# A change to a kernel

A Trainium2 kernel in raw Bass for eight cores. Each change is traced through the code before it is run; then its result is given, and at the end why.

## The inputs

From the reference program:

~~~python
D_MODEL = 1024
BATCH = 1
SEQ = 1024
DEPTH = 1
N_MEM = 256
EPS = 1e-5
Q_BLOCK = 128
NEG = -1e30
DIFF_HEADS = 8
DIFF_HD = 64
DIFF_W = DIFF_HEADS * 2 * DIFF_HD
DIL_GROUPS = ((128, 1), (512, 4), (2048, 16))
DIL_HEADS = 4
DIL_HD = 128
DIL_W = len(DIL_GROUPS) * DIL_HEADS * DIL_HD
DIL_OUT = DIL_HEADS * DIL_HD
X_HEADS = 4
X_HD = D_MODEL // X_HEADS
D_FF = 2816
CONV_W = 3
IN_SIZES = (DIFF_W, DIFF_W, DIFF_W, DIL_W, DIL_W, DIL_W, 2 * D_MODEL)
N_IN = sum(IN_SIZES)
SPLIT_POINTS = tuple(sum(IN_SIZES[:i + 1]) for i in range(len(IN_SIZES) - 1))
kernel_name = "hybrid_diff_dilated_gated_block"
_drawn_inputs = setup_inputs
def setup_inputs(seed: int = 0) -> dict:
    key = jax.random.key(seed)
    ks = jax.random.split(key, 24)
    f32 = jnp.float32
    def w(k, fan_in, fan_out):
        return jax.random.normal(k, (DEPTH, fan_in, fan_out), f32) * fan_in ** -0.5
    def gain(k, shape):
        return 1.0 + 0.02 * jax.random.normal(k, shape, f32)
    return {
        "x": jax.random.normal(ks[0], (BATCH, SEQ, D_MODEL), f32),
        "mem": jax.random.normal(ks[1], (BATCH, N_MEM, D_MODEL), f32),
        "mix_norm_g": gain(ks[2], (DEPTH, D_MODEL)),
        "w_in": w(ks[3], D_MODEL, N_IN),
        "b_gate": 0.02 * jax.random.normal(ks[4], (DEPTH, 2 * D_MODEL), f32),
        "lam_q1": 0.1 * jax.random.normal(ks[5], (DEPTH, DIFF_HD), f32),
        "lam_k1": 0.1 * jax.random.normal(ks[6], (DEPTH, DIFF_HD), f32),
        "lam_q2": 0.1 * jax.random.normal(ks[7], (DEPTH, DIFF_HD), f32),
        "lam_k2": 0.1 * jax.random.normal(ks[8], (DEPTH, DIFF_HD), f32),
        "diff_subln_g": gain(ks[9], (DEPTH, 2 * DIFF_HD)),
        "w_branch_diff": w(ks[10], DIFF_W, D_MODEL),
        "w_branch_dil": w(ks[11], DIL_OUT, D_MODEL),
        "w_out": w(ks[12], D_MODEL, D_MODEL),
        "cross_norm_g": gain(ks[13], (DEPTH, D_MODEL)),
        "mem_norm_g": gain(ks[14], (DEPTH, D_MODEL)),
        "w_cq": w(ks[15], D_MODEL, D_MODEL),
        "w_ckv": w(ks[16], D_MODEL, 2 * D_MODEL),
        "w_co": w(ks[17], D_MODEL, D_MODEL),
        "ffn_norm_g": gain(ks[18], (DEPTH, D_MODEL)),
        "w_up": w(ks[19], D_MODEL, 2 * D_FF),
        "conv_w": jax.random.normal(ks[20], (DEPTH, CONV_W, D_FF), f32) * CONV_W ** -0.5,
        "conv_b": 0.02 * jax.random.normal(ks[21], (DEPTH, D_FF), f32),
        "w_down": w(ks[22], D_FF, D_MODEL),
        "final_norm_g": gain(ks[23], (D_MODEL,)),
    }
def setup_inputs(seed=0):
    import zlib
    import numpy as np
    out = dict(_drawn_inputs(seed))
    spreads = {}
    factors = {'mix_norm_g': 3.422,
     'b_gate': 8.0,
     'lam_q1': 8.0,
     'lam_k2': 3.228,
     'diff_subln_g': 5.628,
     'cross_norm_g': 8.0,
     'mem_norm_g': 8.0,
     'ffn_norm_g': 3.913,
     'conv_b': 5.384,
     'final_norm_g': 2.907}
    for name, (base, spread) in spreads.items():
        noise = np.random.default_rng([zlib.crc32(name.encode()), seed]).standard_normal(out[name].shape)
        drawn = base * np.exp(spread * noise) if base else spread * noise
        out[name] = __import__('jax').numpy.asarray(drawn.astype(out[name].dtype))
    for name, factor in factors.items():
        out[name] = (out[name] * factor).astype(out[name].dtype)
    return out
~~~

## The kernel

This version passes the check below. Parts that the changes do not touch are left out, as marked.

~~~python
import math
from contextlib import ExitStack
import numpy as np
import concourse.bass as bass
from concourse import mybir
ALU = mybir.AluOpType
ACT = mybir.ActivationFunctionType
AX_X = mybir.AxisListType.X
F32 = mybir.dt.float32
F32R = mybir.dt.float32r
CORES = 8
P = 128
D = 1024
S = 1024
MEM = 256
EPS = 1e-5
NK = D // P
HALF = 512
OWN = S // CORES
HALO = 2
Q = HALO + OWN
POS_Q = S - Q
POS_OWN = S - OWN
NB = S // P
# ... lines 25 to 27 left out
X_H = 4
FF_T = 2816 // P
# ... lines 30 to 40 left out
KEPT_KEYS = DIL_H * DIL_KEYS_1
W_MEM = 0
W_DIL = W_MEM + 2 * NK
W_DIFF = W_DIL + 9 * DIL_H
# ... lines 45 to 47 left out
W_BR_DIFF = W_BR_DIL + NK // 2
W_OUT = W_BR_DIFF + NK
W_CQ = W_OUT + NK
# ... lines 51 to 64 stand in the diff
RAW = 5
SPLIT = 4
TAIL_RAW = 16
TAIL_FREE = (4, 5, 7, 9, 14, 15)
TAIL_SLOTS = TAIL_FREE + tuple(i for i in range(TAIL_RAW) if i not in TAIL_FREE)
DOWN_SPLIT = 4
PAIRS = 6
# ... lines 72 to 84 left out
def ring_order():
    order = [("w", n) for n in range(W_DIL)]
# ... lines 87 to 98 left out
RING = ring_order()
RING_AT = {key: i for i, key in enumerate(RING)}
C_MIX, C_CROSS, C_MEM, C_FFN = (NK * i for i in range(4))
# ... lines 102 to 113 left out
STAGED = 4
# ... lines 115 to 122 left out
def plan():
    fill, turned, done = {}, {}, {}
    def project(key, tile=None):
        fill[key] = len(fill)
        if tile is not None:
            done[tile] = len(fill)
# ... lines 129 to 152 left out
    for key in (("p1", 0), ("p1", 1), ("ph1",), ("pt", 0), ("pt", 1), ("pt", 2), ("ph", 2), ("pt", 3), ("ph", 3)):
# ... lines 154 to 177 left out
    for name, first in (("br_diff", W_BR_DIFF), ("out", W_OUT), ("cq", W_CQ), ("co", W_CO)):
        for v in range(NK // 2):
            done[first + 2 * v] = len(fill) + 1
            project((name, v), first + 2 * v + 1)
            if name == "cq" and v >= 2:
                g = v - 2
                if g:
                    cross_outputs(0)
                project(("xs", g))
# ... lines 187 to 197 stand in the diff
        turn(("o", h - 1))
    for i in range(2):
        turn(("a", h, i))
    if h % 2:
        turn(("o", h))
FILL, TURN, DONE = plan()
def turn_banks():
    bank, before, last = {}, {}, {}
    for key, i in TURN.items():
        bank[key] = 0 if key[0] == "kt" else i % 2
        before[key] = last.get(bank[key])
        last[bank[key]] = key
    return bank, before
# ... lines 211 to 218 stand in the diff
    mv_dram = nc.dram_tensor("mem_values", [P, 2 * D], F32, kind="Internal").ap()
    xt_dram = nc.dram_tensor("x_by_token", [NK, P, S], F32, kind="Internal").ap()
    with ExitStack() as ctx:
        def sb(name, shape, dt=F32, scope=ctx):
            return scope.enter_context(nc.sbuf_tensor(name, shape, dt))
        def sem(name):
            return ctx.enter_context(nc.semaphore(name))
        ps = ctx.enter_context(nc.psum_tensor("ps", [P, 8, HALF], F32))
        SC, TB, STAT = 2, 6, 7
        idn = sb("idn", [P, P])
        ones = sb("ones", [P, 2])
        neg_half = sb("neg_half", [P, 16])
        col = sb("col", [P, C_ALL])
        small = sb("small", [P, 64])
# ... lines 233 to 236 left out
        lam_dot, lam_exp = small[:, 2:4], small[:, 4:6]
# ... lines 238 to 240 left out
        own_stats = small[:, 21:23]
        neg_all, den_all, own_weight = (small[:, at:at + 1] for at in (18, 19, 20))
        sign = small[:, 25:26]
        slope = dl_small[:, 0:1]
        dl_mx, dl_m = dl_small[:, 1:11], dl_small[:, 11:16]
# ... lines 246 to 251 stand in the diff
                return [sb(p[0], p[1], p[2] if len(p) > 2 else F32, scope) for p in parts]
        ATTN = 16632
        early = (("attn", [P, ATTN]), ("raw", [P, RAW, NK, P]), ("w_hi", [P, SPLIT, NK, P], F32R),
# ... lines 255 to 277 left out
        _, qp_hi, qp_lo = phase(("gap6", [P, 10352]), ("qp_hi", [P, 2, 5, P], F32R), ("qp_lo", [P, 2, 5, P], F32R))
# ... lines 279 to 286 left out
        _, wk = phase(("gap7", [P, ATTN + RAW * D]), ("wk", [P, 2, DIL_H, NK, P]))
# ... lines 288 to 294 left out
        _, mn_f = phase(("gap0", [P, 10 * S]), ("mn_f", [P, NK, MEM]))
# ... lines 296 to 298 left out
        _, k_rows = phase(("gap3", [P, to_keys + KEPT_KEYS]), ("k_rows", [P, KEPT_KEYS]))
        _, x_more = phase(("gap2", [P, to_keys]), ("x_more", [P, 2, S]))
# ... lines 301 to 303 left out
        _, gates = phase(("gap4", [P, to_keys]), ("gates", [P, 2 * NK, Q]))
        mem_x = view(4 * S, NK * MEM).rearrange("p (k m) -> p k m", k=NK)
        mem_k = view(6 * S, NK * MEM).rearrange("p (k m) -> p k m", k=NK)
        mem_v = view(8 * S, 2 * D).rearrange("p (j e) -> p j e", j=2)
        o_flat = o_all[:, :, :].rearrange("p a b -> p (a b)")
        _, mem_sqs = phase(("gap8", [P, ATTN + RAW * D + 2 * SPLIT * D + 2 * NK * S - NK * MEM]), ("mem_sqs", [P, NK, MEM]))
        _, xt_st = phase(("gap9", [P, ATTN + RAW * D]), ("xt_st", [P, STAGED, NB, P]))
# ... lines 311 to 317 stand in the diff
                ("qpad", [P, NK, 32]), ("px", [P, X_H, MEM]), ("pxh", [P, MEM]), ("pxT", [P, 2, X_H, Q]),
# ... lines 319 to 327 stand in the diff
        w_in = [sem(f"w_in{i}") for i in range(RAW)]
        tail_in = [sem(f"tail_in{i}") for i in range(TAIL_RAW)]
        w_rounded, w_rounded_act, w_ready = (
            sem(n) for n in ("w_rounded", "w_rounded_act", "w_ready"))
        k_rounded, k_ready, q_rounded = (sem(n) for n in ("k_rounded", "k_ready", "q_rounded"))
        wk_first, wk_in = sem("wk_first"), [sem(f"wk_in{i}") for i in range(2)]
        xt_full, xt_free = sem("xt_full"), sem("xt_free")
        xt_out = [sem(f"xt_out{i}") for i in range(STAGED)]
        qp_rounded, s_done, s_taken, qpad_zero, own_row = (sem(n) for n in ("qp_rounded", "s_done", "s_taken", "qpad_zero", "own_row"))
        u_full, u_free = sem("u_full"), sem("u_free")
        pj_ready, pj_free = sem("pj_ready"), sem("pj_free")
        pair_free = sem("pair_free")
        tb_full, tb_free = sem("tb_full"), sem("tb_free")
        mem_sq, mem_sum, mem_ss, mem_stat, mem_spread = (
            sem("mem_" + n) for n in ("sq", "sum", "ss", "stat", "spread"))
        mem_in = [sem(f"mem_in{i}") for i in range(3)]
        w_first = [sem(f"w_first{i}") for i in range(HALVED)]
        mem_rows, mem_scaled = sem("mem_rows"), sem("mem_scaled")
        mem_out, mem_back = sem("mem_out"), sem("mem_back")
        x_in = [sem(f"x_in{i}") for i in range(NK)]
# ... lines 348 to 354 stand in the diff
            sem("dl_" + n) for n in ("s", "sum", "max", "neg", "exp", "rec", "prob", "zero"))
        df_s, df_max, df_hstat, df_neg, df_exp, df_rec, df_coef, df_scaled, df_comb, df_halo, df_turned = (
            sem("df_" + n) for n in ("s", "max", "hstat", "neg", "exp", "rec", "coef", "scaled", "comb", "halo", "turned"))
        gate_ok, sub_halo, sub_sq, sub_ss, sub_ms, sub_root, sub_spread, sub_ok = (
            sem(n) for n in ("gate_ok", "sub_halo", "sub_sq", "sub_ss", "sub_ms", "sub_root", "sub_spread", "sub_ok"))
# ... lines 360 to 370 stand in the diff
        block = ctx.enter_context(nc.Block())
        def bank(b, n=HALF):
            return ps[:, b, 0:n]
        def banks(b, n):
            return ps[:, b:b + -(-n // HALF), :].rearrange("p b n -> p (b n)")[:, 0:n]
        def pj_bank(key):
            return FILL[key] % MEM_BANKS if key[0] in ("mk", "mv") else (FILL[key] + 1) % 2
        def pj(key, n, rows=P):
            return ps[0:rows, pj_bank(key), 0:n]
# ... lines 380 to 388 stand in the diff
            return raw[:, RING_AT["w", n] % RAW] if n < W_TAIL else tail_raw[:, TAIL_SLOTS[(n - W_TAIL) % TAIL_RAW]]
        def down_tile(f):
            return raw_tile(FF_TILE["down", f]).rearrange("p k e -> p (k e)")
        def arrived(i):
            return w_in[i % RAW], 16 * (i // RAW + 1)
        def x_block(b):
            return raw[:, RING_AT["x", b] % RAW]
        def turned_x(k):
            return TB - 2 * (k % 2)
        def by_block(ap):
            return ap.rearrange("p (i c r) -> p r c i", c=2, r=4)
        def loaded(n):
# ... lines 401 to 406 stand in the diff
            if by_act(i):
                return w_rounded_act, i + 1
            return w_rounded, sum(not by_act(j) for j in range(i + 1))
# ... lines 410 to 415 left out
        def over(ap, n):
            return ap.unsqueeze(1).to_broadcast([P, n, ap.shape[-1]])
        @block.sync
        def _(sp):
            def fill_ring(i):
                kind, n = RING[i]
# ... lines 422 to 436 left out
                sp.dma_start(raw[:, i % RAW], source).then_inc(w_in[i % RAW], 16)
            def load(n):
                if n < W_TAIL + len(TAIL_FREE):
                    sp.wait_ge(tb_full, TURN["do", DIL_H - 1] + 1)
                    sp.wait_ge(diff_table, 2)
                elif n < W_TAIL + TAIL_RAW:
# ... lines 443 to 448 stand in the diff
                sp.dma_start(raw_tile(n), w_stream[n]).then_inc(s, 16)
            def load_keys(g):
# ... lines 451 to 513 left out
            for i in range(to_own + DIL_H - 1, len(RING)):
                fill_ring(i)
                ahead = i - RING_AT["w", W_DIFF + 12]
# ... lines 517 to 536 left out
        def _(pool):
# ... lines 538 to 549 left out
            def root(means, mean_ok, value, signal):
                pool.wait_ge(mean_ok, value)
                pool.tensor_tensor(means, means, neg_half[0:means.shape[0], 0:means.shape[-1]],
                                   ALU.pow).then_inc(signal, 1)
# ... lines 554 to 610 left out
                if i == SPLIT_NO[dil_tile("k", 0, DIL_H - 1)]:
                    clear_queries()
                    dil_tables()
# ... lines 614 to 627 stand in the diff
            def wait_bank(key):
                if key[0] in ("mk", "mv"):
                    if FILL[key] >= MEM_BANKS:
                        pe.wait_ge(pj_free, FILL[key] - MEM_BANKS + 1)
                else:
                    pe.wait_ge(pj_free, FILL[key] - 1)
            def project(key, n, hi, lo, cols, between=()):
                place = SPLIT_NO[n] % SPLIT
                out_ap = pj(key, cols.stop - cols.start)
                if key[-1] == 0:
                    pe.wait_ge(*ready(SPLIT_NO[n]))
                wait_bank(key)
                for k in range(NK):
                    pe.matmul(out_ap, w_hi[:, place, k, :], hi[:, k, cols], start=(k == 0), stop=False)
                    pe.matmul(out_ap, w_hi[:, place, k, :], lo[:, k, cols], start=False, stop=False)
                    last = pe.matmul(out_ap, w_lo[:, place, k, :], hi[:, k, cols], start=False, stop=(k == NK - 1))
                    if between and 1 <= k <= STEPS:
                        between.pop(0)()
                last.then_inc(pj_ready, 1)
# ... lines 647 to 663 left out
            def token_sums(b, squares, tiles, size):
                for c, first in enumerate(tiles):
                    for k in range(len(squares)):
                        tokens = first if isinstance(first, slice) else slice(first, first + size)
                        last = pe.matmul(ps[0:size, b, c:c + 1], squares[k][:, tokens], ones[:, 0:1],
                                         start=(k == 0), stop=(k == len(squares) - 1))
                return last
# ... lines 671 to 750 left out
            def project_window(key, n):
# ... lines 752 to 754 left out
                for k in range(NK):
                    out_ap = pj(key, DIL_KEYS_1)
# ... lines 757 to 783 left out
            def scores(n):
# ... lines 785 to 787 left out
                for r in range(4):
                    out_ap = ps[:, SC + 2 * g + r // 2, r % 2 * 256:(r % 2 + 1) * 256]
# ... lines 790 to 840 left out
            def dil_out(h):
# ... lines 842 to 844 left out
                out_ap = bank(tb(key), Q)
# ... lines 846 to 962 left out
            for j in range(2 * NK):
# ... lines 964 to 978 left out
                if j == GATES_EARLY + 6:
                    pe.wait_ge(sub_root, 1)
                    for h in range(DIFF_H):
                        for t, first in enumerate(Q_TILES):
                            last = spread(SC + h // 3, sub_rt[:, 2 * h + t:2 * h + t + 1], (h % 3) * Q + first, Q_TILE)
# ... lines 984 to 995 stand in the diff
                    pe.wait_ge(*loaded(n))
                    for k in range(NK):
                        if gated is not None and j == 0:
                            gated(k)
                        last = pe.matmul(ps[:, pair_bank(key), j * Q:(j + 1) * Q], raw_tile(n)[:, k, :], source[:, k, :],
                                         start=(k == 0), stop=(k == NK - 1))
# ... lines 1002 to 1008 stand in the diff
                    last = spread(TB, st_rt[i][:, t:t + 1], first, Q_TILE)
                last.then_inc(st_spread, 1)
            for v in range(NK // 2):
                key = ("br_dil", v)
                wait_pair(key)
                pe.wait_ge(*loaded(W_BR_DIL + v))
# ... lines 1015 to 1043 left out
            def cross_turns(g):
                heads = (2 * g, 2 * g + 1)
# ... lines 1046 to 1079 left out
            for v in range(NK // 2):
                project_pair(("cq", v), (W_CQ + 2 * v, W_CQ + 2 * v + 1), xg,
                             None if v else lambda k: pe.wait_ge(xg_ok, k + 1))
# ... lines 1083 to 1094 left out
                if v == NK // 2 - 1:
                    cross_turns(1)
                cross_out(v, 0)
# ... lines 1098 to 1107 stand in the diff
                        own_spread(1)
                if kind == "down":
                    if f == 0:
                        for k in range(NK):
                            pe.matmul(ps[:, 4 + k // 4, (k % 4) * P:(k % 4 + 1) * P], x_own[:, k, HALO:Q], idn[:, :],
                                      start=(k % 4 == 0), stop=False, skip_group_check=True)
                    pe.wait_ge(d_ready, f + 1)
                    pe.wait_ge(m_ready, f + 1)
# ... lines 1116 to 1127 left out
        def _(dve):
# ... lines 1129 to 1168 left out
            for n in range(2 * NK):
                if n <= NK // 2:
                    dve.wait_ge(pj_ready, FILL["mk", n] + 1)
                    dve.tensor_copy(mem_k[:, n, :], pj(("mk", n), MEM)).then_inc(pj_free, 1)
# ... lines 1173 to 1191 left out
                if n == NK:
                    first = mem_k[:, 0:NK // 2 + 1, :]
# ... lines 1194 to 1206 left out
            for h, (key, at) in enumerate(K_ROWS):
                dve.wait_ge(pj_ready, FILL[key] + 1)
                dve.tensor_tensor(k_rows[:, at].rearrange("p (b i) -> p b i", b=NB), pj(key, DIL_KEYS_1).rearrange("p (b i) -> p b i", b=NB),
                                  rstd_window[:, :, 94:], ALU.mult).then_inc(pj_free, 1)
            def take_query(g, h):
                key, queries = ("dq", g, h), dl_q[:, g - 1, h, :]
                dve.wait_ge(pj_ready, FILL[key] + 1)
# ... lines 1214 to 1217 left out
                take_query(1, h)
            take_query(2, 0)
            dve.wait_ge(lam_in, 16)
# ... lines 1221 to 1239 stand in the diff
                for half in range(2):
                    if half and between is not None:
                        between()
                    key = ("qp", n, half)
                    heads = slice(64 * half, 64 * half + 64)
# ... lines 1245 to 1250 left out
                    dve.tensor_tensor(lo[:, 4].rearrange("p (h i) -> p h i", h=2)[:, :, 0:HALO], rows[:, :, 0:HALO],
                                      hi[:, 4].rearrange("p (h i) -> p h i", h=2)[:, :, 0:HALO], ALU.subtract).then_inc(pj_free, 1)
# ... lines 1253 to 1335 left out
            def take_weighed(r):
                halo = 8 if r >= 2 else 0
                for q in range(4):
# ... lines 1339 to 1343 left out
                    for c in range(2):
                        for j in range(2):
                            at = c * (192 + halo) + 32 * j
                            out_ap = dl_u[1][:, k, :, HALO:Q].rearrange("p k h (i s r) -> p r s k h i", s=4, r=4)[:, r, c + 2 * j]
# ... lines 1348 to 1353 left out
                    out_ap = dl_u[0][:, k, :, HALO:Q].rearrange("p k h (i r) -> p r k h i", r=4)[:, r]
# ... lines 1355 to 1452 left out
            def take_two(key, out_ap, other, op):
                dve.wait_ge(pj_ready, FILL[key] + 1)
                dve.tensor_tensor(out_ap, two(key), other, op).then_inc(pair_free, 1)
# ... lines 1456 to 1475 left out
            dve.tensor_scalar(rstd[:, 0, :], bank(TB, Q), X_SCALE, None, ALU.mult).then_inc(st_scaled, 1)
            dve.wait_ge(st_scaled, 1)
            def query(v):
                key = ("cq", v)
                take_two(key, qx[:, 2 * v:2 * v + 2, :], over(rstd[:, 0, :], 2), ALU.mult)
                dve.wait_ge(pair_free, pair_no(key) + 1)
                dve.wait_ge(const_ok, 4 + DIL_H)
                dve.tensor_copy(qpad[:, 2 * v:2 * v + 2, 0:HALO], qx[:, 2 * v:2 * v + 2, 0:HALO]).then_inc(qpad_ok, 1)
            def cross_max(g):
                key = ("xs", g)
                scores = ps[:, pair_bank(key), 0:2 * MEM].rearrange("p (h m) -> p h m", h=2)
# ... lines 1487 to 1494 stand in the diff
                dve.reciprocal(x_rd[:, heads], x_den[:, heads]).then_inc(pair_free, 1)
                dve.wait_ge(pair_free, pair_no(("xs", g)) + 1)
                dve.tensor_tensor(px[:, heads, :], px[:, heads, :], x_rd[:, heads].unsqueeze(2).to_broadcast([P, 2, MEM]),
                                  ALU.mult).then_inc(xs_prob, 1)
            def take_values_of(h):
                dve.wait_ge(pj_ready, FILL["xo", h] + 1)
                dve.tensor_copy(co[:, 2 * h:2 * h + 2, :], two(("xo", h))).then_inc(pair_free, 1)
            def halo_max(g):
                key, rows = ("xh", g), slice(64 * g, 64 * g + 64)
                dve.wait_ge(pj_ready, FILL[key] + 1)
                dve.tensor_reduce(xh_mx[rows], ps[rows, pair_bank(key), 0:MEM], AX_X, ALU.max).then_inc(xh_max, 1)
# ... lines 1506 to 1526 left out
            for v in range(NK // 2):
                k = slice(2 * v, 2 * v + 2)
# ... lines 1529 to 1559 stand in the diff
            dve.tensor_scalar(fin_rt, fin_sum[:, 0:1], fin_sum[:, 1:2], EPS, ALU.add, ALU.add).then_inc(fin_stat, 1)
            dve.wait_ge(gain_in, 16)
            dve.wait_ge(fin_stat, 2)
            for i in range(2):
                cols = slice(i * HALF, (i + 1) * HALF)
# ... lines 1565 to 1567 left out
        def _(act):
            def turn_out(key, out_ap, source):
                act.wait_ge(tb_full, TURN[key] + 1)
                act.activation(out_ap, source, ACT.Copy).then_inc(tb_free, 1)
# ... lines 1572 to 1587 left out
            def split_x(k):
                gain = col[:, C_MIX + k:C_MIX + k + 1]
                act.activation(h_hi[:, k, :].rearrange("p (r c i) -> p r c i", r=4, c=2), by_block(x_slot[k % len(x_slot)]), ACT.Copy,
                               scale=gain).then_inc(x_hi, 1)
# ... lines 1592 to 1607 left out
            for k in range(NK):
                act.wait_ge(mem_in[min(k // 2, 2)], 16)
                act.activation(mn_f[:, k, :], mem_x[:, k, :], ACT.Copy,
                               scale=col[:, C_MEM + k:C_MEM + k + 1]).then_inc(mem_scaled, 1)
# ... lines 1612 to 1669 left out
            def take_far(r):
# ... lines 1671 to 1676 left out
                for c in range(2):
                    scale = x_rt[:, 2 * r + c:2 * r + c + 1]
# ... lines 1679 to 1681 left out
                    last = act.activation(dl_pT[r % 2][:, c, at:at + 64].rearrange("p (s h i) -> p s h i", s=2, h=DIL_H), far, ACT.Copy,
                                          scale=scale)
                last.then_inc(tb_free, 1)
            def take_far_halo(r):
# ... lines 1686 to 1688 left out
                for b, (c, at) in enumerate(((0, 192), (1, 192), (1, 196))):
                    last = act.activation(dl_pT[r % 2][:, c, at:at + DIL_H], blocks[:, b, :, r - 2], ACT.Copy,
                                          scale=x_rt[:, 2 * r + c:2 * r + c + 1])
                last.then_inc(tb_free, 1)
            def dil_out(h):
                key = ("do", h)
                act.wait_ge(tb_full, TURN[key] + 1)
                act.activation(o_all[:, DIFF_H + h, :], bank(tb(key), Q), ACT.Copy).then_inc(tb_free, 1)
            def diff_out(h):
# ... lines 1698 to 1700 left out
                act.activation(o_all[:, h, HALO:Q], bank(tb(key), OWN), ACT.Copy).then_inc(tb_free, 1)
            def diff_copies(h):
                copies = []
                for i in range(2):
                    copies.append(lambda key=("a", h, i), i=i:
                                  turn_out(key, df_aT[:, 4 * i:4 * i + 4, 0:OWN], blocks_of(key, 4)))
                return copies
            def keys_over(copies, keys):
                for key, at in keys:
                    for copy in copies[:STEPS]:
# ... lines 1711 to 1719 stand in the diff
            round_absorbed(0)
            take_turned_keys(2)
            round_absorbed(1)
# ... lines 1723 to 1728 left out
            for r in range(4):
                row = dl_p[:, r].rearrange("p g n -> p (g n)")
                act.activation(row, row, ACT.Exp, bias=dl_m[:, r:r + 1], accum_out=dl_den[:, r:r + 1]).then_inc(dl_exp, 1)
            act.activation(dl_ph, dl_ph, ACT.Exp, bias=dl_m[:, 4:5], accum_out=dl_den[:, 4:5]).then_inc(dl_exp, 1)
# ... lines 1733 to 1783 left out
            act.activation(sq[:, :, :], o_all[:, 0:DIFF_H, :], ACT.Square).then_inc(sub_sq, 1)
            act.wait_ge(pj_free, FILL["gate", 2 * NK - 1] + 1)
            for at in (NK, 0):
                act.activation(gates[:, at:at + NK, :], gates[:, at:at + NK, :], ACT.Sigmoid).then_inc(gate_ok, 1)
            def feed(name, v, c_gain):
                act.wait_ge(pair_free, pair_no((name, v)) + 1)
                for k in (2 * v, 2 * v + 1):
                    act.activation(xg[:, k, :], x_own[:, k, :], ACT.Copy,
                                   scale=col[:, c_gain + k:c_gain + k + 1]).then_inc(xg_ok, 1)
                act.activation(sq[:, 2 * v:2 * v + 2, :], x_own[:, 2 * v:2 * v + 2, :], ACT.Square).then_inc(sq_ok, 1)
# ... lines 1794 to 1800 stand in the diff
                                   accum_out=x_den[:, h:h + 1]).then_inc(xs_exp, 1)
            def cross_turned(g):
                key = ("xp", g)
                act.wait_ge(tb_full, TURN[key] + 1)
                act.activation(pxT[:, :, 2 * g:2 * g + 2, HALO:Q],
                               bank(tb(key)).rearrange("p (j h q) -> p j h q", j=2, h=2), ACT.Copy).then_inc(tb_free, 1)
# ... lines 1807 to 1811 left out
            def halo_turned(g):
                key = ("xph", g)
                act.wait_ge(tb_full, TURN[key] + 1)
                act.activation(pxT[:, :, 2 * g:2 * g + 2, 0:HALO],
                               ps[:, tb(key), 0:P].rearrange("p (j h q) -> p j h q", j=2, h=2)[:, :, :, 0:HALO], ACT.Copy).then_inc(tb_free, 1)
            for g in range(2):
                cross_exp(g)
# ... lines 1819 to 1828 stand in the diff
                if f >= DOWN_SPLIT:
                    act.wait_ge(pj_ready, DONE[FF_TILE["down", f - DOWN_SPLIT]])
                act.activation(d_hi[:, f % DOWN_SPLIT, :], down_tile(f), ACT.Copy).then_inc(d_rounded, 1)
            def round_gated(f):
                act.wait_ge(m_ok, f + 1)
# ... lines 1834 to 1854 stand in the diff
                act.wait_ge(down_done, i + 1)
                act.activation(result_rows[:, i * HALF:(i + 1) * HALF], bank(4 + i), ACT.Square, scale=D ** -0.5,
                               accum_out=fin_sum[:, i:i + 1]).then_inc(fin_sq, 1)
def tiles_of(w, cols=slice(None)):
    return w.reshape(w.shape[0] // P, P, -1, P).transpose(2, 1, 0, 3)[cols]
def weight_stream(a):
    w_in, w_up, w_down, w_ckv = (a[n][0] for n in ("w_in", "w_up", "w_down", "w_ckv"))
    dil0, gate0 = 3 * DIFF_H, 3 * DIFF_H + 9 * DIL_H
    order = []
    for s in range(DIL_H):
        for kind in (1, 0, 2):
# ... lines 1866 to 1873 left out
    up, down = tiles_of(w_up), w_down.reshape(FF_T, P, NK, P)
    ff = {"a": lambda f: up[f], "b": lambda f: up[FF_T + f], "down": lambda f: down[f]}
    parts.append(np.stack([ff[kind](f) for kind, f in ff_order()]))
# ... lines 1877 to 1906 left out
def kernel(**inputs):
# ... lines 1908 to 1926 left out
    args = [nc.dram_tensor(n, v.shape, mybir.dt.from_np(v.dtype), kind="ExternalInput").ap()
            for n, v in in_maps[0].items()]
    args.append(nc.dram_tensor("result", (OWN, D), F32, kind="ExternalOutput").ap())
# ... lines 1930 to 1932 left out
~~~

## The check

Each version is built for the chip and then run in the instruction-level simulator with its race detector on. The run must end, and the outputs must be finite and agree with the reference within bounds. A version can fail by a data race, a semaphore race, a deadlock, NaN or inf, wrong values, a read of memory that it has not written, or a refusal by the build. The simulator fills memory that was never written with NaN and refuses most reads of bytes that still belong to an earlier tile.

## Change 1, to the kernel above

~~~diff
--- before.py
+++ after.py
@@ -51,14 +51,31 @@
 W_CO = W_CQ + NK
 W_FF = W_CO + NK
 FF_LAG = 3
+FF_GROUP = 4
+FF_GROUPS = -(-FF_T // FF_GROUP)
+def gates_at(f):
+    first = FF_GROUP * ((f - 1) // FF_GROUP + 1) + 2 * ((f - 1) % FF_GROUP)
+    return [i for i in (first, first + 1) if f and (f - 1) % FF_GROUP < 2 and i < FF_T]
 def ff_order():
-    order = []
+    order = [("a", 0)] + [("b", i) for i in range(FF_GROUP)] + [("down", 0)]
+    for f in range(FF_T):
+        if f:
+            order.append(("a", f))
+        order += [("b", i) for i in gates_at(f)]
+        if f + 1 < FF_T:
+            order.append(("down", f + 1))
+    return order
+def ff_steps():
     for f in range(FF_T + FF_LAG):
         if f < FF_T:
-            order += [("a", f), ("b", f)]
+            yield "a", f
+        late = 1 if f < FF_GROUP else 0
+        if f < FF_T and f % FF_GROUP == late:
+            yield "bt", f // FF_GROUP
+        if f < FF_T and f % FF_GROUP == late + 1:
+            yield "bT", f // FF_GROUP
         if f >= FF_LAG:
-            order.append(("down", f - FF_LAG))
-    return order
+            yield "down", f - FF_LAG
 FF_TILE = {key: W_FF + i for i, key in enumerate(ff_order())}
 W_TOTAL = W_FF + len(FF_TILE)
 DOWN_NO = {FF_TILE["down", f]: f for f in range(FF_T)}
@@ -187,11 +204,9 @@
                 project(("xh", g))
                 if g:
                     cross_outputs(1)
-    for kind, f in ff_order():
-        if kind == "a":
-            done[FF_TILE[kind, f]] = len(fill) + 1
-        else:
-            project((kind, f), FF_TILE[kind, f])
+    for kind, f in ff_steps():
+        if kind != "bT":
+            project((kind, f), FF_TILE.get((kind, f)))
     return fill, turned, done
 def diff_turns(turn, h):
     if h % 2:
@@ -211,8 +226,9 @@
 TURN_BANK, TURN_BEFORE = turn_banks()
 FIRST_PAIR = FILL["br_dil", 0]
 KEYS_NO = {key: i for i, key in enumerate(key for key in FILL if key[0] == "k")}
-N_PAIRS = FILL["b", 0] - FIRST_PAIR
-UP_RING = 4
+N_PAIRS = FILL["a", 0] - FIRST_PAIR
+UP_RING = 3
+GATE_NO = {FF_TILE["b", f]: f for f in range(FF_T)}
 Q_TILES, Q_TILE = (0, Q - 66), 66
 def trunk_layer(nc, x, mem, w_stream, columns, ident, lambdas, final_gain, bias_diff, bias_diff_halo, bias_dil, bias_dil_halo, out):
     mk_dram = nc.dram_tensor("mem_keys", [P, NK * MEM], F32, kind="Internal").ap()
@@ -246,6 +262,7 @@
         dl_den, dl_rd = dl_small[:, 16:21], dl_small[:, 21:26]
         mem_rt, x_rt, sub_rt = small[:, 34:36], small[:, 36:44], small[0:Q_TILE, 44:60]
         st_rt = [small[0:Q_TILE, 60:62], small[0:Q_TILE, 62:64]]
+        tok_rt = small[:, 28:29]
         fin_sum, fin_rt = small[:, 26:28], small[:, 6:7]
         def phase(*parts):
             with ExitStack() as scope:
@@ -311,7 +328,7 @@
         lam_rows = o_flat[:, 2 * MEM:2 * MEM + 4 * 64].rearrange("p (i e) -> p i e", i=4)
         lam_tmp = o_flat[:, 3 * MEM:3 * MEM + 2 * 64].rearrange("p (i e) -> p i e", i=2)
         mem_rstd, sq_mem = o_flat[:, 0:MEM], o_flat[:, MEM:2 * MEM]
-        tail = (("tail_raw", [P, TAIL_RAW, NK, P]), ("gap1", [P, ATTN - TAIL_RAW * D + (RAW - 1) * D]),
+        tail = (("tail_raw", [P, TAIL_RAW, NK, P]), ("b_hi", [P, FF_GROUP, NK, P], F32R), ("gap1", [P, ATTN - TAIL_RAW * D + (RAW - 1) * D - FF_GROUP * D]),
                 ("result_rows", [P, D]),
                 ("y_dil", [P, NK, Q]), ("y", [P, NK, Q]), ("x_own", [P, NK, Q]), ("xg", [P, NK, Q]), ("sq", [P, NK, Q]),
                 ("rstd", [P, 4, Q]), ("sq_sum", [P, Q]), ("mk", [P, NK, MEM]), ("mv", [P, 2, D]), ("qx", [P, NK, Q]),
@@ -319,9 +336,16 @@
                 ("co", [P, NK, Q]), ("x_st", [P, 24]), ("ab", [P, 3, 2, Q]), ("cv", [P, 3, OWN]), ("mm", [P, 3, OWN]),
                 ("m_hi", [P, 3, OWN], F32R), ("m_lo", [P, 3, OWN], F32R), ("d_hi", [P, DOWN_SPLIT, D], F32R),
                 ("d_lo", [P, DOWN_SPLIT, D], F32R), ("gain_row", [P, D]))
-        (tail_raw, _, result_rows, y_dil, y, x_own, xg, sq, rstd, sq_sum, mk, mv, qx, qpad, px, pxh, pxT, co, x_st, ab, cv, mm,
+        (tail_raw, b_hi, _, result_rows, y_dil, y, x_own, xg, sq, rstd, sq_sum, mk, mv, qx, qpad, px, pxh, pxT, co, x_st, ab, cv, mm,
          m_hi, m_lo, d_hi, d_lo, gain_row) = phase(*tail)
         assert sum(math.prod(p[1][1:]) for p in tail) <= to_keys
+        def over_tail(name, first, shape, dt):
+            names = [p[0] for p in tail]
+            at = sum(math.prod(p[1][1:]) for p in tail[:names.index(first)])
+            return phase(("under_" + name, [P, at]), (name, shape, dt))[1]
+        b_lo = over_tail("b_lo", "mk", [P, FF_GROUP, NK, P], F32R)
+        b_rows = over_tail("b_rows", "y_dil", [P, 2, HALF], F32)
+        xg_hi, xg_lo = over_tail("xg_hi", "qx", [P, NK, OWN], F32R), over_tail("xg_lo", "px", [P, NK, OWN], F32R)
         x_mx, x_den, x_rd, x_nm = x_st[:, 0:4], x_st[:, 4:8], x_st[:, 8:12], x_st[:, 16:20]
         xh_mx, xh_nm, xh_den, xh_rd = (x_st[:, at:at + 1] for at in (12, 13, 14, 15))
         const_in, cols_in, idn_in, const_ok, warm = sem("const_in"), sem("cols_in"), sem("idn_in"), sem("const_ok"), sem("warm")
@@ -348,7 +372,7 @@
         x_sq, x_acc, x_ss, x_ms, x_root, x_spread, x_rstd = (
             sem("x_" + n) for n in ("sq", "acc", "ss", "ms", "root", "spread", "rstd"))
         x_hi, x_lo, own_joined, own_normed = sem("x_hi"), sem("x_lo"), sem("own_joined"), sem("own_normed")
-        lam_in, lam_dots, lam_exps, lam_ok = sem("lam_in"), sem("lam_dots"), sem("lam_exps"), sem("lam_ok")
+        lam_in, lam_ok = sem("lam_in"), sem("lam_ok")
         dil_table_in, diff_table_in = sem("dil_table_in"), sem("diff_table_in")
         dil_table, diff_table = sem("dil_table"), sem("diff_table")
         dl_s, dl_sum, dl_max, dl_neg, dl_exp, dl_rec, dl_prob, dl_zero = (
@@ -360,11 +384,13 @@
         y_ok, own_in = sem("y_ok"), sem("own_in")
         xg_ok, sq_ok, sq_added, st_ss, st_ms, st_root, st_spread, st_scaled = (
             sem(n) for n in ("xg_ok", "sq_ok", "sq_added", "st_ss", "st_ms", "st_root", "st_spread", "st_scaled"))
-        qpad_ok, xs_max, xs_neg, xs_exp, xs_prob = (sem(n) for n in ("qpad_ok", "xs_max", "xs_neg", "xs_exp", "xs_prob"))
+        qpad_ok, xs_max, xs_exp, xs_prob = (sem(n) for n in ("qpad_ok", "xs_max", "xs_exp", "xs_prob"))
         xh_max, xh_exp, xh_prob = (sem(n) for n in ("xh_max", "xh_exp", "xh_prob"))
-        conv0, conv1, conv2, gelu_ok, m_ok, m_rounded, m_ready = (
-            sem(n) for n in ("conv0", "conv1", "conv2", "gelu_ok", "m_ok", "m_rounded", "m_ready"))
+        conv0, conv_ok, gelu_ok, m_ok, m_rounded, m_ready = (
+            sem(n) for n in ("conv0", "conv_ok", "gelu_ok", "m_ok", "m_rounded", "m_ready"))
         d_rounded, d_ready, down_done = sem("d_rounded"), sem("d_ready"), sem("down_done")
+        b_rounded, b_ready, b_ready_dve, xg_split, b_rows_ok = (
+            sem(n) for n in ("b_rounded", "b_ready", "b_ready_dve", "xg_split", "b_rows_ok"))
         gain_in, fin_sq, fin_stat, fin_done, fin_out = (
             sem(n) for n in ("gain_in", "fin_sq", "fin_stat", "fin_done", "fin_out"))
         TABLES = 2 + 4 + 2 + 5
@@ -380,9 +406,9 @@
         def tb(key):
             return TB + TURN_BANK[key]
         def pair_no(key):
-            return N_PAIRS + key[1] if key[0] == "b" else FILL[key] - FIRST_PAIR
+            return N_PAIRS + key[1] if key[0] == "a" else FILL[key] - FIRST_PAIR
         def pair_bank(key):
-            return key[1] % UP_RING if key[0] == "b" else (pair_no(key) + SC) % PAIRS
+            return key[1] % UP_RING if key[0] == "a" else (pair_no(key) + SC) % PAIRS
         def two(key):
             return ps[:, pair_bank(key), 0:2 * Q].rearrange("p (j q) -> p j q", j=2)
         def raw_tile(n):
@@ -401,6 +427,16 @@
             if n < W_TAIL:
                 return arrived(RING_AT["w", n])
             return tail_in[(n - W_TAIL) % TAIL_RAW], 16 * ((n - W_TAIL) // TAIL_RAW + 1)
+        def by_pool(f):
+            return f < FF_GROUP or f % 2 == 1
+        def low_ready(f):
+            if by_pool(f):
+                return b_ready, sum(by_pool(i) for i in range(f + 1))
+            return b_ready_dve, sum(not by_pool(i) for i in range(f + 1))
+        def group(g):
+            return range(FF_GROUP * g, min(FF_GROUP * (g + 1), FF_T))
+        def turned_gate(f):
+            return ps[:, TB + (f // FF_GROUP + 1) % 2, f % FF_GROUP * P:(f % FF_GROUP + 1) * P]
         def by_act(i):
             return i < BY_ACT
         def rounded(i):
@@ -443,6 +479,8 @@
                     sp.wait_ge(tb_full, TURN["o", DIFF_H - 1] + 1)
                 elif n - TAIL_RAW in DOWN_NO:
                     sp.wait_ge(d_ready, DOWN_NO[n - TAIL_RAW] + 1)
+                elif n - TAIL_RAW in GATE_NO:
+                    sp.wait_ge(*low_ready(GATE_NO[n - TAIL_RAW]))
                 else:
                     sp.wait_ge(pj_ready, DONE[n - TAIL_RAW])
                 s, _ = loaded(n)
@@ -614,14 +652,19 @@
             pool.wait_ge(pj_ready, FILL["v", DIFF_H - 1, 1] + 1)
             pool.memset(qpad[:, :, :], 0.0).then_inc(const_ok, 1)
             root(sub_rt, sub_ms, 1, sub_root)
-            for i in range(2):
-                root(st_rt[i], st_ms, i + 1, st_root)
-            for f in range(FF_T):
-                n = FF_TILE["down", f]
-                pool.wait_ge(*loaded(n))
-                pool.wait_ge(d_rounded, f + 1)
-                pool.tensor_tensor(d_lo[:, f % DOWN_SPLIT, :], down_tile(f), d_hi[:, f % DOWN_SPLIT, :].bitcast(F32),
-                                   ALU.subtract).then_inc(d_ready, 1)
+            root(st_rt[0], st_ms, 1, st_root)
+            def low_gate(f):
+                pool.wait_ge(b_rounded, f + 1)
+                pool.tensor_tensor(b_lo[:, f % FF_GROUP], raw_tile(FF_TILE["b", f]), b_hi[:, f % FF_GROUP].bitcast(F32),
+                                   ALU.subtract).then_inc(b_ready, 1)
+            pool.wait_ge(pj_ready, FILL["xo", X_H - 1] + 1)
+            for f in group(0):
+                low_gate(f)
+            root(st_rt[1], st_ms, 2, st_root)
+            root(tok_rt, st_ms, 3, st_root)
+            for f in range(FF_GROUP, FF_T):
+                if by_pool(f):
+                    low_gate(f)
             root(fin_rt, fin_stat, 1, fin_stat)
         @block.tensor
         def _(pe):
@@ -984,12 +1027,12 @@
                     last.then_inc(sub_spread, 1)
             pe.wait_ge(sub_ok, 3)
             def wait_pair(key):
-                if key[0] == "b" and key[1] < UP_RING:
+                if key[0] == "a" and key[1] < UP_RING:
                     pe.wait_ge(pair_free, max(i for i in range(N_PAIRS) if (i + SC) % PAIRS == key[1]) + 1)
                 elif pair_no(key) < PAIRS and pair_bank(key) < SC:
                     pe.wait_ge(pj_free, FIRST_PAIR)
                 elif pair_no(key) >= PAIRS:
-                    pe.wait_ge(pair_free, pair_no(key) - (UP_RING if key[0] == "b" else PAIRS) + 1)
+                    pe.wait_ge(pair_free, pair_no(key) - (UP_RING if key[0] == "a" else PAIRS) + 1)
             def project_pair(key, tiles, source, gated=None):
                 wait_pair(key)
                 for j, n in enumerate(tiles):
@@ -1002,7 +1045,10 @@
                 last.then_inc(pj_ready, 1)
             def own_sums(i):
                 pe.wait_ge(sq_added, i + 1)
-                token_sums(STAT, [sq_sum[:, :]], Q_TILES, Q_TILE).then_inc(st_ss, 1)
+                last = token_sums(STAT, [sq_sum[:, :]], Q_TILES, Q_TILE)
+                if i:
+                    last = pe.matmul(ps[:, STAT, 2:3], sq_sum[:, HALO:Q], ones[:, 0:1], start=True, stop=True)
+                last.then_inc(st_ss, 1)
             def own_spread(i):
                 pe.wait_ge(st_root, i + 1)
                 for t, first in enumerate(Q_TILES):
@@ -1098,10 +1144,43 @@
             cross_values(1)
             for v in range(NK // 2):
                 cross_out(v, 1)
-            for kind, f in ff_order():
-                if kind == "b":
-                    project_pair(("b", f), (FF_TILE["a", f], FF_TILE["b", f]), xg,
-                                 None if f else lambda k: pe.wait_ge(xg_ok, NK + k + 1))
+            def gate_rows(g):
+                key, n = ("bt", g), len(group(g))
+                if g:
+                    pe.wait_ge(b_rows_ok, 2 * g - 1)
+                else:
+                    pe.wait_ge(pair_free, max(i for i in range(N_PAIRS) if (i + SC) % PAIRS == UP_RING) + 1)
+                    pe.wait_ge(xg_split, 2)
+                for f in group(g):
+                    pe.wait_ge(*low_ready(f))
+                out_ap = ps[:, UP_RING, 0:n * P]
+                for k in range(NK):
+                    pe.matmul(out_ap, xg_hi[:, k, :], b_hi[:, 0:n, k, :], start=(k == 0), stop=False)
+                    pe.matmul(out_ap, xg_hi[:, k, :], b_lo[:, 0:n, k, :], start=False, stop=False)
+                    last = pe.matmul(out_ap, xg_lo[:, k, :], b_hi[:, 0:n, k, :], start=False, stop=(k == NK - 1))
+                last.then_inc(pj_ready, 1)
+            def turn_gates(g):
+                pe.wait_ge(b_rows_ok, 2 * g + 1)
+                if g >= 2:
+                    pe.wait_ge(m_ok, FF_GROUP * (g - 1))
+                for i in range(len(group(g))):
+                    last = pe.transpose(turned_gate(FF_GROUP * g + i), b_rows[:, g % 2, i * P:(i + 1) * P], idn[:, :])
+                last.then_inc(b_rows_ok, 1)
+            for kind, f in ff_steps():
+                if kind == "bt":
+                    gate_rows(f)
+                if kind == "bT":
+                    turn_gates(f)
+                if kind == "a":
+                    key = ("a", f)
+                    wait_pair(key)
+                    pe.wait_ge(*loaded(FF_TILE[key]))
+                    for k in range(NK):
+                        if f == 0:
+                            pe.wait_ge(xg_ok, NK + k + 1)
+                        last = pe.matmul(ps[:, pair_bank(key), 0:Q], raw_tile(FF_TILE[key])[:, k, :], xg[:, k, :],
+                                         start=(k == 0), stop=(k == NK - 1))
+                    last.then_inc(pj_ready, 1)
                     if f == 0:
                         own_sums(1)
                     if f == 1:
@@ -1221,19 +1300,19 @@
             dve.wait_ge(cols_in, 16)
             for i in range(2):
                 dve.tensor_tensor_reduce(lam_tmp[:, i, :], lam_rows[:, 2 * i, :], lam_rows[:, 2 * i + 1, :], 1.0, 0.0, ALU.mult, ALU.add,
-                                         lam_dot[:, i:i + 1]).then_inc(lam_dots, 1)
+                                         lam_dot[:, i:i + 1]).then_inc(lam_ok, 1)
             dve.tensor_scalar(sub_gain, col[:, C_SUB:C_SUB + 1], 1.0 - LAM_INIT, None, ALU.mult).then_inc(lam_ok, 1)
-            dve.wait_ge(lam_exps, 1)
+            dve.wait_ge(lam_ok, 4)
             dve.scalar_tensor_tensor(neglam, lam_exp[:, 1:2], -LAM_INIT, lam_exp[:, 0:1], ALU.add,
                                      ALU.subtract).then_inc(lam_ok, 1)
-            dve.wait_ge(lam_ok, 2)
+            dve.wait_ge(lam_ok, 5)
             dve.scalar_tensor_tensor(sign, col[:, C_COMB + 1:C_COMB + 2], neglam, col[:, C_COMB:C_COMB + 1],
                                      ALU.mult, ALU.add).then_inc(lam_ok, 1)
             dve.wait_ge(idn_in, 16)
             by_row = idn[:, :].rearrange("p (j i) -> p j i", j=PARTS)
             dve.tensor_reduce(part_mask, by_row, AX_X, ALU.add).then_inc(lam_ok, 1)
             dve.tensor_reduce(sel[:, 0:TURN_BLOCK], idn[:, :].rearrange("p (j i) -> p i j", j=PARTS), AX_X, ALU.add).then_inc(lam_ok, 1)
-            dve.wait_ge(lam_ok, 5)
+            dve.wait_ge(lam_ok, 8)
             dve.tensor_scalar(sign_mask, part_mask, sign, None, ALU.mult)
             dve.tensor_copy(sel[:, TURN_BLOCK:].rearrange("p (j i) -> p j i", i=TURN_BLOCK), over(sel[:, 0:TURN_BLOCK], PARTS - 1))
             def low_absorbed(n, between=None):
@@ -1487,8 +1566,8 @@
                 heads = slice(2 * g, 2 * g + 2)
                 dve.wait_ge(pj_ready, FILL[key] + 1)
                 dve.tensor_reduce(x_mx[:, heads], scores, AX_X, ALU.max).then_inc(xs_max, 1)
-                dve.wait_ge(xs_max, g + 1)
-                dve.tensor_scalar(x_nm[:, heads], x_mx[:, heads], -1.0, None, ALU.mult).then_inc(xs_neg, 1)
+                dve.wait_ge(xs_max, 2 * g + 1)
+                dve.tensor_scalar(x_nm[:, heads], x_mx[:, heads], -1.0, None, ALU.mult).then_inc(xs_max, 1)
             def cross_norm(g):
                 heads = slice(2 * g, 2 * g + 2)
                 dve.wait_ge(xs_exp, 2 * g + 2)
@@ -1529,31 +1608,48 @@
                 take_two(("co", v), x_own[:, k, :], x_own[:, k, :], ALU.add)
             add_squares(1)
             own_mean(1)
+            dve.tensor_scalar(tok_rt, ps[:, STAT, 2:3], 1.0 / D, EPS, ALU.mult, ALU.add).then_inc(st_ms, 1)
+            dve.wait_ge(xg_split, 1)
+            dve.tensor_tensor(xg_lo[:, :, :], xg[:, :, HALO:Q], xg_hi[:, :, :].bitcast(F32), ALU.subtract).then_inc(xg_split, 1)
             dve.wait_ge(st_spread, 2)
             dve.tensor_tensor(rstd[:, 1, :], bank(TB, Q), col[:, C_MASK:C_MASK + Q], ALU.mult).then_inc(st_scaled, 1)
             dve.wait_ge(st_scaled, 2)
+            def low_down(f):
+                dve.wait_ge(d_rounded, f + 1)
+                dve.tensor_tensor(d_lo[:, f % DOWN_SPLIT, :], down_tile(f), d_hi[:, f % DOWN_SPLIT, :].bitcast(F32),
+                                  ALU.subtract).then_inc(d_ready, 1)
+            def low_gate(f):
+                dve.wait_ge(b_rounded, f + 1)
+                dve.tensor_tensor(b_lo[:, f % FF_GROUP], raw_tile(FF_TILE["b", f]), b_hi[:, f % FF_GROUP].bitcast(F32),
+                                  ALU.subtract).then_inc(b_ready_dve, 1)
             def gated(f):
                 dve.wait_ge(gelu_ok, f + 1)
                 if f >= 3:
                     dve.wait_ge(m_ready, f - 2)
-                dve.tensor_tensor(mm[:, f % 3, :], cv[:, f % 3, :], ab[:, f % 3, 1, HALO:Q], ALU.mult).then_inc(m_ok, 1)
+                dve.wait_ge(b_rows_ok, 2 * (f // FF_GROUP) + 2)
+                dve.tensor_tensor(mm[:, f % 3, :], cv[:, f % 3, :], turned_gate(f), ALU.mult).then_inc(m_ok, 1)
             def split_gated(f):
                 dve.wait_ge(m_rounded, f + 1)
                 dve.tensor_tensor(m_lo[:, f % 3, :], mm[:, f % 3, :], m_hi[:, f % 3, :].bitcast(F32),
                                   ALU.subtract).then_inc(m_ready, 1)
+            LOW_GATE_AT = {f - 2 - f % FF_GROUP // 2: [f] for f in range(FF_GROUP, FF_T) if not by_pool(f)}
             for f in range(FF_T):
-                take_two(("b", f), ab[:, f % 3], over(rstd[:, 1, :], 2), ALU.mult)
+                dve.wait_ge(pj_ready, FILL["a", f] + 1)
+                dve.tensor_tensor(ab[:, f % 3, 0, :], ps[:, pair_bank(("a", f)), 0:Q], rstd[:, 1, :], ALU.mult).then_inc(pair_free, 1)
                 if f:
                     gated(f - 1)
                 dve.wait_ge(conv0, f + 1)
-                for tap, done in ((1, conv1), (2, conv2)):
+                for tap in (1, 2):
                     w_tap = col[:, C_CONVW + tap * FF_T + f:C_CONVW + tap * FF_T + f + 1]
                     dve.scalar_tensor_tensor(cv[:, f % 3, :], ab[:, f % 3, 0, tap:tap + OWN], w_tap, cv[:, f % 3, :],
-                                             ALU.mult, ALU.add).then_inc(done, 1)
+                                             ALU.mult, ALU.add).then_inc(conv_ok, 1)
                     if tap == 1:
-                        dve.wait_ge(conv1, f + 1)
+                        dve.wait_ge(conv_ok, 2 * f + 1)
                 if f:
                     split_gated(f - 1)
+                low_down(f)
+                for ahead in LOW_GATE_AT.get(f, ()):
+                    low_gate(ahead)
             gated(FF_T - 1)
             split_gated(FF_T - 1)
             dve.wait_ge(fin_sq, 2)
@@ -1711,9 +1807,9 @@
                         copy()
                     del copies[:STEPS]
                     round_keys(key, at)
-            act.wait_ge(lam_dots, 2)
+            act.wait_ge(lam_ok, 3)
             act.wait_ge(cols_in, 16)
-            act.activation(lam_exp, lam_dot, ACT.Exp).then_inc(lam_exps, 1)
+            act.activation(lam_exp, lam_dot, ACT.Exp).then_inc(lam_ok, 1)
             act.wait_ge(qpad_zero, 2)
             take_turned_keys(0)
             take_turned_keys(1)
@@ -1794,7 +1890,7 @@
             for v in range(NK // 2):
                 feed("out", v, C_CROSS)
             def cross_exp(g):
-                act.wait_ge(xs_neg, g + 1)
+                act.wait_ge(xs_max, 2 * g + 2)
                 for j in range(2):
                     h = 2 * g + j
                     act.activation(px[:, h, :], ps[:, pair_bank(("xs", g)), j * MEM:(j + 1) * MEM], ACT.Exp, bias=x_nm[:, h:h + 1],
@@ -1819,10 +1915,23 @@
                 halo_exp(g)
                 cross_turned(g)
                 halo_turned(g)
+            def round_gate(f):
+                act.wait_ge(*loaded(FF_TILE["b", f]))
+                if f >= FF_GROUP:
+                    act.wait_ge(pj_ready, FILL["bt", f // FF_GROUP - 1] + 1)
+                act.activation(b_hi[:, f % FF_GROUP], raw_tile(FF_TILE["b", f]), ACT.Copy).then_inc(b_rounded, 1)
+            def take_gates(g):
+                n = len(group(g)) * P
+                act.wait_ge(pj_ready, FILL["bt", g] + 1)
+                act.wait_ge(st_root, 3)
+                if g >= 2:
+                    act.wait_ge(b_rows_ok, 2 * (g - 1))
+                act.activation(b_rows[:, g % 2, 0:n], ps[:, UP_RING, 0:n], ACT.Copy, scale=tok_rt).then_inc(b_rows_ok, 1)
             for v in range(NK // 2):
                 feed("co", v, C_FFN)
+                round_gate(v)
             def gelu(f):
-                act.wait_ge(conv2, f + 1)
+                act.wait_ge(conv_ok, 2 * f + 2)
                 act.activation(cv[:, f % 3, :], cv[:, f % 3, :], ACT.Gelu).then_inc(gelu_ok, 1)
             def round_down(f):
                 act.wait_ge(*loaded(FF_TILE["down", f]))
@@ -1834,21 +1943,26 @@
                 if f >= 3:
                     act.wait_ge(pj_ready, DONE[FF_TILE["down", f - 3]])
                 act.activation(m_hi[:, f % 3, :], mm[:, f % 3, :], ACT.Copy).then_inc(m_rounded, 1)
-            for f in range(2):
-                round_down(f)
+            act.wait_ge(xg_ok, 2 * NK)
+            act.activation(xg_hi[:, :, :], xg[:, :, HALO:Q], ACT.Copy).then_inc(xg_split, 1)
+            round_down(0)
             for f in range(FF_T):
                 if f:
                     gelu(f - 1)
-                act.wait_ge(pair_free, pair_no(("b", f)) + 1)
+                act.wait_ge(pair_free, pair_no(("a", f)) + 1)
                 if f >= 3:
                     act.wait_ge(m_ok, f - 2)
                 act.activation(cv[:, f % 3, :], ab[:, f % 3, 0, 0:OWN], ACT.Identity,
                                scale=col[:, C_CONVW + f:C_CONVW + f + 1],
                                bias=col[:, C_CONVB + f:C_CONVB + f + 1]).then_inc(conv0, 1)
+                if f % FF_GROUP == (1 if f < FF_GROUP else 0):
+                    take_gates(f // FF_GROUP)
                 if f:
                     round_gated(f - 1)
-                if f + 2 < FF_T:
-                    round_down(f + 2)
+                for i in gates_at(f):
+                    round_gate(i)
+                if f + 1 < FF_T:
+                    round_down(f + 1)
             gelu(FF_T - 1)
             round_gated(FF_T - 1)
             for i in range(2):
~~~

### Trace

1. The diff in order.
- `FF_GROUP`, `gates_at`, `ff_order`, `ff_steps`: new weight order and step order. `plan`: FILL gets `a`, `bt`, `down`.
- `UP_RING` 4→3, `GATE_NO`, `tok_rt` at small column 28.
- Tail: `b_hi` taken from `gap1`. Overlays: `b_lo` on mk/mv, `b_rows` on y_dil, `xg_hi` on qx, `xg_lo` on px.
- Merged semaphores: `lam_ok`, `xs_max`, `conv_ok`. New: `b_rounded`, `b_ready`, `b_ready_dve`, `xg_split`, `b_rows_ok`.
- SP load wait on `low_ready`. Pool splits gates, DVE splits down.
- PE: single `a` matmuls, `gate_rows` in bank 3, `turn_gates` in banks 6/7, third STAT sum.
- DVE and ACT loops follow.

2. Space. `gap1` = 16632-16384+4096-4096 = 248 words, positive, and the total is unchanged, so the assert holds. `b_hi` covers words 16384..20480, and `result_rows` stays at 20728. `b_lo` needs 4096 words: mk 8·256 + mv 2·1024 = 4096 exactly. `b_rows` has 1024 of y_dil's 1040, `xg_hi` 1024 of qx's 1040, and `xg_lo` 1024 = px's 4·256.

3. Are old readers of the overlays finished? `b_lo` is first written by Pool after `pj_ready >= FILL["xo", X_H-1]+1`. That covers every xs and xh read of mk and every xo read of mv in PE order, and the Trainium skill states that matmuls complete in program order. `b_hi` is first written after `feed("co", 0)`, which waits for a co pair to be taken; the ring slots and attention bytes beneath served earlier phases. `xg_hi` is written after `xg_ok` 16, hence after all co pairs, so qx is dead. `xg_lo` follows `xg_split` 1, later still. y_dil is read before the out projection. Closed.

4. `lam_ok`. DVE gives 1, 2, 3; ACT waits 3, then gives 4; DVE waits 4, gives 5, waits 5, gives 6, 7, 8, waits 8. No increment competes. Other waits on it, if any, are in left-out lines. `xs_max`: reduce makes 2g+1, negate 2g+2, and ACT waits 2g+2. `conv_ok`: taps give 2f+1 and 2f+2, all from DVE; the mid wait 2f+1 and gelu's 2f+2 match.

5. Do FILL and PE order agree? Both iterate `ff_steps()`: a0, a1, bt0, a2, (bT0), a3, down0, a4, bt1, down1, a5, (bT1), down2. bT does not touch `pj_ready`. `pair_no(a,f)` = N_PAIRS+f, and one `pair_free` is given per a. For f=3 the wait is N_PAIRS+1, meaning a0 was taken. Good.

6. Rounding and splitting. `gates_at`: f=1→4,5; f=2→6,7; f=5→8,9; f=6→10,11; f=17→20,21; f=18→none. Every gate is rounded once, in order, so `b_rounded >= f+1` names the right tile. `LOW_GATE_AT`: gate 4 at DVE step 2, 6 at 3, 8 at 6, 10 at 7, 20 at 18, each one step after its ACT rounding. Pool takes 0..3 and the odd ones; `low_ready` counts the same sets. Slot reuse: `round_gate(4)` waits for bt0, and the `b_lo` writers inherit that through `b_rounded`. Pool and DVE also inherit the load's arrival through ACT's `loaded` wait.

7. Can the 16-slot stream stall? Offsets from W_FF: a0=0, b0..b3=1..4, d0=5, d1=6, a1=7, b4=8, b5=9, d2=10, a2=11, b6,b7=12,13, d3=14, a3=15, d4=16, a4=17, d5=18, a5=19, b8,b9=20,21. b9 waits for `d_ready` 1, given at DVE step 0, while ACT needs b9 at step 5. b10 (24) waits for gate 4's split at DVE step 2 and is needed at ACT step 6. b12 (32) waits for d4's `d_ready` 5, DVE step 4, and is needed at step 9. b0..b3 wait only for cq tiles. Each dependency is several steps old.

8. Start-up cycle? DVE step 1 `gated(0)` waits `b_rows_ok` 2, from PE in step 2. PE reaches it through a2 (fresh bank 2, old pairs free) and bt0 (gates 0..3, `xg_split` 2). ACT step 1 gives `take_gates(0)` after `conv0`, needing only a1 taken, which DVE does before `gated(0)`. `st_root` 3: Pool finishes gates 0..3, which ACT rounded after the co feeds, then roots 2 and 3; their means come from DVE before its loop. PE `own_spread(1)` needs `st_root` 2 only. No cycle.

9. Middle: ACT step 4 `take_gates(1)` needs bt1, which needs gates 4..7: ACT steps 1-2, DVE steps 2-3, Pool. ACT step 5 `round_down(6)` waits for down2, after a5 and bT1; bT1 needs `b_rows_ok` 3, given in ACT step 4. End: bt5 at 20, bT5 at 21 with `m_ok` 16; `gated(21)` waits 12 = 2·5+2. It runs out.

10. `b_rows_ok` has two incrementers. ACT gives 2g+1, PE 2g+2. Could ACT's take(g+1) precede PE's turn g? take(g+1) waits for bt(g+1) on `pj_ready`, issued behind turn g on PE, where matmuls and transposes finish in order. PE's turn g waits 2g+1. The sequence is therefore fixed. Buffer g%2: ACT waits 2(g-1), turn g-2's value. Right.

11. PSUM. Bank 3: `gate_rows(0)` waits for its last pair, later ones for 2g-1 (ACT's read). Is bank 7, also STAT, free for turn 0? DVE's read of column 2 precedes `st_ms` 3, `st_root` 3, and ACT's increment on which turn 0 waits. Bank 6 for turn 1 waits 3, after ACT saw a4 taken, so DVE's rstd read is over. Turn g≥2 waits `m_ok` 4(g-1): the same bank's group g-2 ends at gate 4(g-1)-1. DVE meanwhile reads the other bank. Banks 4 and 5: PE passed `xg_ok` 16, which implies all earlier pairs were freed.

12. Third STAT matmul: start=True clears bits, not data, in the bank, so columns 0 and 1 survive; the increment sits on the last matmul. All 128 partitions of column 2 are written before `tok_rt` reads them.

13. Arithmetic. xg_hi is [channel, token] stationary and b_hi is [channel, 4 gates, 128] moving, so the output is [token, 512], one bank. The token scale on partitions is `tok_rt` = (mean+eps)^-0.5. Transposition gives [feature, token], matching cv. The three-term split keeps precision. The mask is no longer applied to the gate, but only own tokens are used and the halo columns are dropped; the mask's values are not printed. `gated` has one PSUM and one SBUF input. Pool touches SBUF only.

14. Down split on DVE: `low_down(f)` waits `d_rounded` f+1, ACT step f-1 (f=0 before the loop). d_lo slot reuse is inherited from ACT's DONE wait on down f-4. SP's reuse by `d_ready` follows both readers.

15. Column 28 of `small`: printed columns are 2:6, 6, 18:23, 25, 26:28 and 34:64. Left-out definitions might touch 28; nothing printed does.

16. No fault found. The riskiest new access is PE's turn into bank 7 over STAT, closed by ACT's `act.wait_ge(st_root, 3)`, and then group reuse, closed by `pe.wait_ge(m_ok, FF_GROUP * (g - 1))`. The forecast is a pass, with residual risk in any unprinted `lam_ok` waits and column 28.

Verdict before the run: it passes the check (chance of passing: 80 in 100).

### Result

The version passed the check. It also gave the right result on a Trainium2 chip.

## Why change 1 passed

A near version deadlocked:

~~~text
DeadlockException: Deadlock detected!
simulate(): machine quiescent with 28 timeline(s) still parked — deadlock:
  core 0 I-442: parked on SemWait { wait: SyncWait { sync_type: semaphore, id: 248, ant_name: Some("b_ready_dve"), wait_mode: sem_ge_imm, wait_value: Some(1), wait_reg: None }, receive_overhead_ns: 0 }
  core 0 I-4553: parked on SemWait { wait: SyncWait { sync_type: semaphore, id: 250, ant_name: Some("b_rows_ok"), wait_mode: sem_ge_imm, wait_value: Some(1), wait_reg: None }, receive_overhead_ns: 29 }
[cut]
~~~

From that version to this one:

~~~diff
--- before.py
+++ after.py
@@ -54,16 +54,15 @@
 FF_GROUP = 4
 FF_GROUPS = -(-FF_T // FF_GROUP)
+def gates_at(f):
+    first = FF_GROUP * ((f - 1) // FF_GROUP + 1) + 2 * ((f - 1) % FF_GROUP)
+    return [i for i in (first, first + 1) if f and (f - 1) % FF_GROUP < 2 and i < FF_T]
 def ff_order():
-    order = []
-    for f in range(FF_T + FF_LAG):
-        if f < FF_T:
+    order = [("a", 0)] + [("b", i) for i in range(FF_GROUP)] + [("down", 0)]
+    for f in range(FF_T):
+        if f:
             order.append(("a", f))
-        if f == 0:
-            order += [("b", i) for i in range(FF_GROUP)]
-        if f % FF_GROUP < 2:
-            first = FF_GROUP * (f // FF_GROUP + 1) + 2 * (f % FF_GROUP)
-            order += [("b", i) for i in range(first, min(first + 2, FF_T))]
-        if f >= FF_LAG:
-            order.append(("down", f - FF_LAG))
+        order += [("b", i) for i in gates_at(f)]
+        if f + 1 < FF_T:
+            order.append(("down", f + 1))
     return order
 def ff_steps():
@@ -1634,4 +1633,5 @@
                 dve.tensor_tensor(m_lo[:, f % 3, :], mm[:, f % 3, :], m_hi[:, f % 3, :].bitcast(F32),
                                   ALU.subtract).then_inc(m_ready, 1)
+            LOW_GATE_AT = {f - 2 - f % FF_GROUP // 2: [f] for f in range(FF_GROUP, FF_T) if not by_pool(f)}
             for f in range(FF_T):
                 dve.wait_ge(pj_ready, FILL["a", f] + 1)
@@ -1649,6 +1649,5 @@
                     split_gated(f - 1)
                 low_down(f)
-                ahead = FF_GROUP * (f // FF_GROUP + 1) + f % FF_GROUP
-                if ahead < FF_T and not by_pool(ahead):
+                for ahead in LOW_GATE_AT.get(f, ()):
                     low_gate(ahead)
             gated(FF_T - 1)
@@ -1947,8 +1946,5 @@
             act.wait_ge(xg_ok, 2 * NK)
             act.activation(xg_hi[:, :, :], xg[:, :, HALO:Q], ACT.Copy).then_inc(xg_split, 1)
-            GATES_AT = {FF_GROUP * g - FF_GROUP + 1 + i: [f for f in (FF_GROUP * g + 2 * i, FF_GROUP * g + 2 * i + 1) if f < FF_T]
-                        for g in range(1, FF_GROUPS) for i in range(2)}
-            for f in range(2):
-                round_down(f)
+            round_down(0)
             for f in range(FF_T):
                 if f:
@@ -1960,12 +1956,12 @@
                                scale=col[:, C_CONVW + f:C_CONVW + f + 1],
                                bias=col[:, C_CONVB + f:C_CONVB + f + 1]).then_inc(conv0, 1)
+                if f % FF_GROUP == (1 if f < FF_GROUP else 0):
+                    take_gates(f // FF_GROUP)
                 if f:
                     round_gated(f - 1)
-                if f + 2 < FF_T:
-                    round_down(f + 2)
-                if f % FF_GROUP == (1 if f < FF_GROUP else 0):
-                    take_gates(f // FF_GROUP)
-                for i in GATES_AT.get(f, ()):
+                for i in gates_at(f):
                     round_gate(i)
+                if f + 1 < FF_T:
+                    round_down(f + 1)
             gelu(FF_T - 1)
             round_gated(FF_T - 1)
~~~

The easiest break is DVE splitting a gate before ACT can round it. In the near version, `ahead` at DVE step 0 is 4, so `low_gate(4)` waits for `b_rounded` 5. ACT rounds gate 4 only in step 1, behind its `pair_free` wait for `("a", 1)`, which DVE gives in step 1. That is a cycle.

The message fits. SP's tile at offset 21 reuses gate 4's slot (offset 5) and waits for `b_ready_dve` 1. PE's `turn_gates(0)` waits for `b_rows_ok` 1, which `take_gates(0)` in ACT step 1 never gives. Assigning the two ids to SP and PE is likely, since the message is cut.

By the code, at least two more cycles lay behind it (neither run alone). ACT step 1 put `round_gated(0)` before `take_gates(0)`: `round_gated(0)` waits for `m_ok` 1, DVE's `gated(0)` gives it only after `b_rows_ok` 2, and PE's `turn_gates(0)` gives that only after `take_gates(0)`. ACT step 1 also put `round_down(3)`, offset 22, before `round_gate(4)`, while SP stood at offset 21 until gate 4 was split.

Now `LOW_GATE_AT` puts gate 4 at DVE step 2, one after its rounding. ACT takes gate rows before `round_gated`, then rounds gates, then rounds only `down` f+1. Down 2, needed in ACT step 1, is at offset 10. Gate 4's slot is reused by b10 at offset 24, first needed in ACT step 6. The rule comes from the code: a wait in one in-order stream must not need work queued behind that stream's own later progress.

The trace in hindsight. The forecast was right. Steps 6 and 7 decided it: step 6 places gate 4's rounding at ACT step 1 and its split at DVE step 2, and step 7 recounts the 16-slot stream; step 8 closes the start-up cycle. The final step names the turn into bank 7 as the riskiest access, although the near version failed in the rounding order, which steps 6 to 8 do cover.

Step 3's "y_dil is read before the out projection", its account of what lay under `b_hi`, and step 15's column 28 rest on left-out lines. The pass settles these for the simulator; the chip run gave the right result too.

To carry over. When work on a streamed tile moves between engines, list for each engine's loop step which tile it rounds, splits or awaits, and check that no wait needs a later step of the same engine, nor a load queued behind a slot which that step frees.
